# A change to a kernel

A Trainium2 kernel in raw Bass. Each change is traced through the code before it is run; then its result is given, and at the end why.

## The inputs

From the reference program:

~~~python
D_MODEL = 2048
BATCH = 1
SEQ = 256
DEPTH = 1
DEC_BATCH = 8
DEC_SEQ = 1
PAST_LEN = 256
PAGE_SIZE = 128
HEAD_DIM = 128
HEADS_PER_GROUP = 4
GROUPS = ((128, 1), (512, 4), (2048, 16))
N_GROUPS = len(GROUPS)
SUB_WIN = 128
ATT_W = HEADS_PER_GROUP * HEAD_DIM
ATT_SCALE = HEAD_DIM ** -0.5
D_CONV = D_MODEL // 2
CONV_W = 3
D_FF = 5632
ROPE_THETA = 10000.0
EPS = 1e-6
IN_SIZES = (D_CONV,) * 3 + (ATT_W,) * (3 * N_GROUPS) + (D_MODEL,) * 2
D_IN_PROJ = sum(IN_SIZES)
IN_SPLITS = tuple(int(s) for s in np.cumsum(IN_SIZES)[:-1])
kernel_name = 'hybrid_shortconv_dilated_swa_decoder_step'
_drawn_inputs = setup_inputs
def setup_inputs(seed: int = 0) -> dict:
    key = jax.random.key(seed)
    ks = jax.random.split(key, 20)
    f32 = jnp.float32
    def nrm(k, shape, scale):
        return jax.random.normal(k, shape, f32) * scale
    w_eff = [min(win, PAST_LEN) for win, _ in GROUPS]
    kv_shape = lambda w: (DEPTH, DEC_BATCH, w, 2, HEADS_PER_GROUP, HEAD_DIM)
    return {
        'x_prompt': nrm(ks[0], (BATCH, SEQ, D_MODEL), 1.0),
        'x_sample': nrm(ks[1], (DEC_BATCH, DEC_SEQ, D_MODEL), 1.0),
        'cache_kv_g1': nrm(ks[2], kv_shape(w_eff[0]), 1.0),
        'cache_kv_g2': nrm(ks[3], kv_shape(w_eff[1]), 1.0),
        'cache_kv_g3': nrm(ks[4], kv_shape(w_eff[2]), 1.0),
        'state_conv_mix': nrm(ks[5], (DEPTH, DEC_BATCH, CONV_W - 1, D_CONV), 1.0),
        'state_conv_ffn': nrm(ks[6], (DEPTH, DEC_BATCH, CONV_W - 1, D_FF), 1.0),
        'norm_mix': 1.0 + nrm(ks[7], (DEPTH, D_MODEL), 0.02),
        'w_in': nrm(ks[8], (DEPTH, D_MODEL, D_IN_PROJ), D_MODEL ** -0.5),
        'conv_mix_w': nrm(ks[9], (DEPTH, CONV_W, D_CONV), CONV_W ** -0.5),
        'w_conv_out': nrm(ks[10], (DEPTH, D_CONV, D_MODEL), D_CONV ** -0.5),
        'w_attn_out': nrm(ks[11], (DEPTH, ATT_W, D_MODEL), ATT_W ** -0.5),
        'w_out': nrm(ks[12], (DEPTH, D_MODEL, D_MODEL), D_MODEL ** -0.5),
        'norm_ffn': 1.0 + nrm(ks[13], (DEPTH, D_MODEL), 0.02),
        'w_ffn_in': nrm(ks[14], (DEPTH, D_MODEL, 2 * D_FF), D_MODEL ** -0.5),
        'ffn_conv_w': nrm(ks[15], (DEPTH, CONV_W, D_FF), CONV_W ** -0.5),
        'ffn_conv_b': nrm(ks[16], (DEPTH, D_FF), 0.01),
        'w_ffn_down': nrm(ks[17], (DEPTH, D_FF, D_MODEL), D_FF ** -0.5),
        'norm_final': 1.0 + nrm(ks[18], (D_MODEL,), 0.02),
    }
def setup_inputs(seed=0):
    import zlib
    import numpy as np
    out = dict(_drawn_inputs(seed))
    spreads = {}
    factors = {'norm_ffn': 2.869, 'ffn_conv_b': 8.0, 'norm_final': 2.818}
    for name, (base, spread) in spreads.items():
        noise = np.random.default_rng([zlib.crc32(name.encode()), seed]).standard_normal(out[name].shape)
        drawn = base * np.exp(spread * noise) if base else spread * noise
        out[name] = __import__('jax').numpy.asarray(drawn.astype(out[name].dtype))
    for name, factor in factors.items():
        out[name] = (out[name] * factor).astype(out[name].dtype)
    return out
~~~

## The kernel

This version passes the check below. Parts that the changes do not touch are left out, as marked.

~~~python
from contextlib import ExitStack
import numpy as np
import concourse.bass as bass
from concourse import mybir
F32 = mybir.dt.float32
F32R = mybir.dt.float32r
ALU = mybir.AluOpType
ACT = mybir.ActivationFunctionType
AX_X = mybir.AxisListType.X
P = 128
D_MODEL = 2048
D_CONV = 1024
D_FF = 5632
HEADS = 4
HEAD_DIM = 128
GROUPS = ((128, 1), (512, 4), (2048, 16))
NG = len(GROUPS)
assert all(d % 2 == 0 for _, d in GROUPS[1:])
SUB_WIN = 128
ATT_W = HEADS * HEAD_DIM
SEQ = 256
BATCH = 8
PAST = 256
T = SEQ + BATCH
ROW_PAIR = 576
# ... lines 26 to 28 left out
KT = D_MODEL // P
CT = D_CONV // P
FT = D_FF // P
# ... lines 32 to 34 left out
TILES = GW // P
N_MODEL, N_CONV, N_ATT = KT // 2, CT // 2, ATT_W // P // 2
# ... lines 37 to 51 left out
MIX_AT = {}
_c = 0
for _n, (_name, _j) in enumerate(WOVEN):
    MIX_AT[_name, _j] = (GROUP0["mix"] + _n, QUAD0["mix"] + _c // RING, _c % RING)
    _c += N_MODEL if _name == "gate_b" else N_ATT
assert QUAD0["mix"] + _c // RING == QUAD0["w_out"]
SAMPLE_ROWS = tuple(min(w, PAST) // d for w, d in GROUPS)
ROWS_A = SAMPLE_ROWS[0]
ROW_G2, ROW_OWN = SAMPLE_ROWS[1], SAMPLE_ROWS[1] + SAMPLE_ROWS[2]
ROWS_B = ROW_OWN + NG
# ... lines 62 to 69 stand in the diff
PAR_CW = 3 * KT
PAR_FW = PAR_CW + 3 * CT
PAR_FB = PAR_FW + 3 * FT
PAR_N = PAR_FB + FT
UNIT_KEYS = 2 * P + (NG - 1) * P
MASK_N = 2 * UNIT_KEYS
ST = 2 + 2 * BATCH
def trunk_program(nc, x_fm, w_in, w_conv_out, w_attn_out, w_out, w_ffn_in, w_ffn_down, params, rope_tab,
                  masks, ident_in, st_mix_in, st_ffn_in, caches, q_new, kv_new,
                  y_out, p_kv, s_kv, conv_state_out, ffn_state_out):
    with ExitStack() as ctx:
        def sem(name):
            return ctx.enter_context(nc.semaphore(name))
# ... lines 83 to 85 left out
        def place(name, shape, dt=F32, at=None):
            off = cursor[0] if at is None else at
            n = size[dt] * int(np.prod(shape[1:]))
            t = nc.alloc_sbuf_tensor_at(name, list(shape), dt, offset=off)
            if at is None:
                cursor[0] = off + -(-n // 32) * 32
            return t
        def place_rows(name, n):
            off = cursor[0] + (224 - cursor[0]) % 256
            cursor[0] = off + 4 * n * ROW_PAIR
            rows = nc.alloc_sbuf_tensor_at(name, [P, n, ROW_PAIR], F32R, offset=off)
            return rows[:, :, 0:T], rows[:, :, T:2 * T]
# ... lines 98 to 101 left out
        h_hi, h_lo = place_rows("h_rows", KT)
        rot_at = cursor[0]
# ... lines 104 to 107 left out
        part = place("part", [P, 2, T])
        par = place("par", [P, PAR_N])
        ident = place("ident", [P, P])
        ones = place("ones", [P, P])
# ... lines 112 to 123 left out
        r_tok = place("r_tok", [P, len(TOKENS)])
# ... lines 125 to 134 left out
        sq0 = place("sq0", [P, KT, T], at=zone + 4 * 12 * T)
# ... lines 136 to 140 left out
        prob = place("prob", [P, UNIT_KEYS], at=tmp_at)
        prob_t = place("prob_t", [P, UNIT_KEYS], at=tmp_at + 4 * UNIT_KEYS)
# ... lines 143 to 146 left out
        tap_tmp = place("tap_tmp", [P, FT, BATCH], at=cursor[0])
# ... lines 148 to 151 left out
        gate_a = place("gate_a", [P, KT, T])
        gate_b = place("gate_b", [P, KT, T])
# ... lines 154 to 156 left out
        k_a = place("k_a", [ROWS_A, 2, ATT_W], at=mix_at - 4 * KT * T)
        k_b = place("k_b", [ROWS_B, 2, ATT_W], at=mix_at - 4 * KT * T + 8 * ATT_W)
        q_a = place("q_a", [ROWS_A, 2, ATT_W], at=mix_at - 4 * KT * T + 16 * ATT_W)
        pt_a = place("pt_a", [ROWS_A, HEADS, BATCH * (STRIP + 1)])
        pt_b = place("pt_b", [ROWS_B, HEADS, BATCH * (STRIP + 1)])
        srows = place("srows", [P, HEAD_DIM], at=st_at)
        q_b = place("q_b", [ROWS_B, 2, ATT_W], at=rot_at)
        end_c = cursor[0]
        cursor[0] = mix_at
        t_hi = place("t_hi", [P, KT, T], F32R)
        t_lo = place("t_lo", [P, KT, T], F32R)
        tf = place("tf", [P, 2, TILES, T])
        sq = place("sq", [P, TILES, T])
        end_d = cursor[0]
        cursor[0] = zone
        f_hi, f_lo = place_rows("f_rows", TILES * PAIRS_A)
        fz = place("fz", [P, TILES, T + 2])
        fy = place("fy", [P, TILES, T])
# ... lines 175 to 186 stand in the diff
        half_landed, half_hi, half_lo = sem("half_landed"), sem("half_hi"), sem("half_lo")
        slots_free = sem("slots_free")
        tile_done = sem("tile_done")
        psum_free = sem("psum_free")
        x_landed = [sem(f"x_landed{i}") for i in range(KT // 2)]
        par_landed, rot_landed, mask_landed, ident_landed, st_landed = (
            sem("par_landed"), sem("rot_landed"), sem("mask_landed"), sem("ident_landed"), sem("st_landed"))
        last_squared = sem("last_squared")
        h_hi_ready, h_lo_ready, squared, part_ready = sem("h_hi_ready"), sem("h_lo_ready"), sem("squared"), sem("part_ready")
        four_summed, part_cleared = sem("four_summed"), sem("part_cleared")
        r_spread = sem("r_spread")
        sumsq_ready, ms_ready, r2_ready, r_ready = sem("sumsq_ready"), sem("ms_ready"), sem("r2_ready"), sem("r_ready")
        ones_ready, zpad_ready = sem("ones_ready"), sem("zpad_ready")
        rot_r_ready, swapped, rope_parts, roped = sem("rot_r_ready"), sem("swapped"), sem("rope_parts"), sem("roped")
        vt_done, vtok_ready = sem("vt_done"), sem("vtok_ready")
        scores_done, masked, negmax_ready, exp_ready, rsum_ready, prob_ready = (
            sem("scores_done"), sem("masked"), sem("negmax_ready"), sem("exp_ready"), sem("rsum_ready"), sem("prob_ready"))
        turned, prob_t_ready, head_done, att_f_ready, att_hi_ready, att_ready = (
            sem("turned"), sem("prob_t_ready"), sem("head_done"), sem("att_f_ready"), sem("att_hi_ready"), sem("att_ready"))
        tap2, tap1, conv_y, conv_yr, ab_hi_ready, ab_ready, z_kept = (
            sem("tap2"), sem("tap1"), sem("conv_y"), sem("conv_yr"), sem("ab_hi_ready"), sem("ab_ready"), sem("z_kept"))
        base_step, base_ready = sem("base_step"), sem("base_ready")
        gathered, srow_done, srow_ready, rows_sent, own_out = (
            sem("gathered"), sem("srow_done"), sem("srow_ready"), sem("rows_sent"), sem("own_out"))
        v_landed, kq_landed, prod_ready, scored = sem("v_landed"), sem("kq_landed"), sem("prod_ready"), sem("scored")
        sturned, snegated, smax_ready, sexp_ready, srsum_ready, sprob_ready, spt_done, spt_ready, shead_done = (
            sem("sturned"), sem("snegated"), sem("smax_ready"), sem("sexp_ready"), sem("srsum_ready"),
            sem("sprob_ready"), sem("spt_done"), sem("spt_ready"), sem("shead_done"))
        pt_zeroed, srows_ready, sturned_back = (
            sem("pt_zeroed"), sem("srows_ready"), sem("sturned_back"))
        satt_f, satt_hi, satt_ready = sem("satt_f"), sem("satt_hi"), sem("satt_ready")
        gate_a_ready, gate_b_ready = sem("gate_a_ready"), sem("gate_b_ready")
        mixed, t_hi_ready, t_ready, x_back = sem("mixed"), sem("t_hi_ready"), sem("t_ready"), sem("x_back")
# ... lines 220 to 226 stand in the diff
                eng.wait_ge(tile_done, (TILES - 1) * group + m + 1)
            else:
                eng.wait_ge(slots_free, 4 * quad + RING + n)
        def wait_taken(eng, group, m):
            eng.wait_ge(psum_free, TILES * group + TILES + m + 1)
        def held(eng):
            eng.sem_inc(holds, 1)
        def tiles(t, first, n=1):
            return t[:, bass.ds(first, n), :]
        def over_tiles(row, n=TILES):
            return row.unsqueeze(1).to_broadcast([P, n, T])
        def par_col(col):
            return par[:, bass.ds(col, 1)]
# ... lines 240 to 243 left out
        def _(sp):
            sp.dma_start(par[:, :], params).then_inc(par_landed, 16)
            def load(weights, k0, col, quad, s, wait=True):
                if wait:
                    sp.wait_ge(lo_ready, 4 * quad + s - RING + 1)
                    held(sp)
                src = weights[k0 * P:(k0 + 2) * P, bass.ds(col, GW)].rearrange("(k p) n -> p k n", p=P)
                sp.dma_start(raw[:, s % RING], src).then_inc(raw_landed[s % RING], 16)
# ... lines 252 to 255 left out
            for q in range(KT // 2):
                sp.dma_start(x_in[:, 2 * q:2 * q + 2, :], x_fm[:, 2 * q:2 * q + 2, :]).then_inc(x_landed[q], 16)
                if q == 0:
                    for k, landed in enumerate((half_landed, raw_landed[0])):
                        sp.dma_start(raw[:, 0, k], w_in[k * P:(k + 1) * P, qkv_col:qkv_col + GW]).then_inc(landed, 16)
# ... lines 261 to 264 left out
            with sp.Fori(1, 9) as i:
# ... lines 266 to 270 left out
            with sp.Fori(0, 4) as i:
                group(w_in, N_MODEL, GW * i + gate_col, 2 * i + QUAD0["gate_a"])
            with sp.Fori(0, 4) as i:
                group(w_conv_out, N_CONV, GW * i, i + QUAD0["conv_out"])
            for name, j in WOVEN:
                _, quad, s0 = MIX_AT[name, j]
# ... lines 277 to 280 left out
            with sp.Fori(0, 4) as i:
                group(w_out, N_MODEL, GW * i, 2 * i + QUAD0["w_out"])
            for half, pairs, n, first in (("a", PAIRS_A, N_DOWN_A, 0), ("b", PAIRS_B, N_DOWN_B, PAIRS_A)):
                with sp.Fori(0, pairs) as i:
                    group(w_ffn_in, N_MODEL, GW * i + (D_FF + GW * first), 4 * i + QUAD0["ffn_" + half])
                    group(w_ffn_in, N_MODEL, GW * i + GW * first, 4 * i + QUAD0["ffn_" + half], s0=N_MODEL)
                with sp.Fori(0, 2) as i:
# ... lines 288 to 297 stand in the diff
            sp.wait_ge(state_stored, 32)
        @block.scalar
        def _(act):
            def hi(quad, s):
                act.wait_ge(raw_landed[s % RING], 16 * quad + 16 * (s // RING + 1))
                act.wait_ge(slots_free, 4 * quad + s + 1)
                act.activation(w_hi[:, s % RING], raw[:, s % RING], ACT.Copy).then_inc(hi_ready, 1)
# ... lines 305 to 307 left out
            def split_rows(norm, src, first, par0, n=TILES):
                for m in range(n):
                    if norm:
                        wait_taken(act, first["group"], m)
                        held(act)
                    act.activation(tiles(h_hi, first["tile"] + m), tiles(src, first["tile"] + m), ACT.Copy,
                                   scale=par_col(first["tile"] + (par0 + m))).then_inc(h_hi_ready, 1)
            def inverse_root(norm):
                act.wait_ge(r2_ready, norm + 1)
                act.activation(r[:, :], r2[:, :], ACT.Sqrt).then_inc(r_ready, 1)
            act.wait_ge(ones_ready, 1)
            act.activation(small[:, 3, 0:1], ones[:, 0:1], ACT.Copy)
            act.wait_ge(par_landed, 16)
            for q in range(KT // 2):
                act.wait_ge(x_landed[q], 16)
                split_rows(0, x_in, {"tile": 2 * q}, PAR_G1, 2)
                if q == 0:
                    for k, landed, ready in ((0, half_landed, half_hi), (1, raw_landed[0], hi_ready)):
                        act.wait_ge(landed, 16)
                        act.activation(w_hi[:, 0, k], raw[:, 0, k], ACT.Copy).then_inc(ready, 1)
# ... lines 328 to 330 left out
            for q in range(4):
                hi(0, RING + 1 + q)
                act.activation(sq0[:, 4 * q:4 * q + 4, :], x_in[:, 4 * q:4 * q + 4, :], ACT.Square).then_inc(squared, 1)
            def rope_inputs(group, unit, wait):
                for m in range(TILES):
# ... lines 336 to 338 left out
                    act.activation(qraw[:, m, :], acc[:, m, 0:T], ACT.Copy).then_inc(psum_free, 1)
                wait_taken(act, group, TILES - 1)
                for dst, src in ((0, 64), (64, 0)):
                    act.activation(qswap[dst:dst + 64, :, :], qraw[src:src + 64, :, :], ACT.Copy).then_inc(swapped, 1)
# ... lines 343 to 363 left out
            for slot in range(6 * N_MODEL):
# ... lines 365 to 376 left out
                for j in range(2):
                    if slot == 24 * j + 17:
                        for m in range(TILES):
                            wait_taken(act, GROUP0["ucb"] + 3 * j + 1, m)
                            act.activation(yb[:, m, :], zb[:, m, 2:2 + T], ACT.Copy,
                                           scale=par_col(PAR_CW + 2 * CT + 4 * j + m)).then_inc(tap2, 1)
# ... lines 383 to 404 left out
            for out, rows, col in ((pt_a, ROWS_A, 512), (pt_b, ROWS_B, 544)):
                act.activation(out[:, :, :].rearrange("p h (b c) -> p h b c", b=BATCH)[:, :, :, 0],
                               side[0:rows, col:col + BATCH * HEADS].rearrange("p (b h) -> p h b", b=BATCH),
                               ACT.Copy).then_inc(spt_ready, 1)
            his(QUAD0["conv_out"], 2 * N_CONV, 4 * N_CONV)
            def mix_hi(j):
                act.wait_ge(mixed, j + 1)
                act.activation(t_hi[:, 4 * j:4 * j + 4, :], tf[:, j % 2], ACT.Copy).then_inc(t_hi_ready, 1)
# ... lines 413 to 421 left out
            def attn_out_group(j, begun):
                _, quad, s0 = MIX_AT["attn_out", j]
# ... lines 424 to 435 left out
            with fetched_loop(mybir.EngineType.Activation, 0, 4) as i:
                his(2 * i + QUAD0["w_out"], 0, N_MODEL)
                split_rows(1, x, {"tile": 4 * i, "group": i + GROUP0["w_out"]}, PAR_G2)
                act.wait_ge(part_ready, i + 4)
                held(act)
                act.activation(sq[:, :, :], tiles(x, 4 * i, 4), ACT.Square).then_inc(squared, 1)
            def ffn_pair(half, pair0, i, peeled):
# ... lines 443 to 448 left out
                for m in range(TILES):
                    wait_taken(act, g, m)
                    held(act)
                    act.activation(fy[:, m, :], fz[:, m, 2:2 + T], ACT.Identity, bias=par_col(4 * p + (PAR_FB + m)),
                                   scale=par_col(4 * p + (PAR_FW + 2 * FT + m))).then_inc(ftap2, 1)
# ... lines 454 to 459 left out
                act.activation(tiles(f_hi, 4 * i, 4), ff[:, :, :], ACT.Copy).then_inc(f_hi_ready, 1)
            ffn_pair("a", 0, 0, True)
            with fetched_loop(mybir.EngineType.Activation, 1, PAIRS_A) as i:
                ffn_pair("a", 0, i, False)
            with fetched_loop(mybir.EngineType.Activation, 0, 2) as i:
                his((2 * N_DOWN_A // RING) * i + QUAD0["down_a"], 0, 2 * N_DOWN_A)
# ... lines 466 to 475 stand in the diff
                his(quad, s0, s0 + N_DOWN_B - (AHEAD if j == 3 else 0))
# ... lines 477 to 492 stand in the diff
                dve.wait_ge(hi_ready, 4 * quad + s + 1)
                dve.tensor_tensor(w_lo[:, s % RING], raw[:, s % RING], w_hi[:, s % RING].bitcast(F32),
                                  ALU.subtract).then_inc(lo_ready, 1)
            def los(quad, s0, s1):
                for s in range(s0 + AHEAD, s1 + AHEAD):
# ... lines 498 to 503 left out
            def split_rows(src, tile, ready0, par0, n=TILES):
                for m in range(n):
                    dve.wait_ge(h_hi_ready, tile + (ready0 + m + 1))
                    dve.scalar_tensor_tensor(tiles(h_lo, tile + m), tiles(src, tile + m), par_col(tile + (par0 + m)),
                                             tiles(h_hi, tile + m).bitcast(F32), ALU.mult,
                                             ALU.subtract).then_inc(h_lo_ready, 1)
            def sum_squares(squares, norm, q):
                dve.wait_ge(squared, q + (4 * norm + 1))
                if norm or q:
                    dve.wait_ge(part_ready, q + 4 * norm)
                dve.tensor_reduce(part[:, 1, :], squares.rearrange("p m t -> p t m"), AX_X, ALU.add).then_inc(four_summed, 1)
                dve.wait_ge(four_summed, q + (4 * norm + 1))
                dve.tensor_tensor(part[:, 0, :], part[:, 0, :], part[:, 1, :], ALU.add).then_inc(part_ready, 1)
            def clear_sum(norm):
                dve.memset(part[:, 0, :], 0.0).then_inc(part_cleared, 1)
                dve.wait_ge(part_cleared, norm + 1)
            def row_factor(norm):
                dve.wait_ge(sumsq_ready, norm + 1)
                dve.tensor_scalar(r2[:, :], side[:, STATS:STATS + T], 1.0 / D_MODEL, EPS, ALU.mult,
                                  ALU.add).then_inc(ms_ready, 1)
# ... lines 524 to 527 left out
            for q in range(KT // 2):
                split_rows(x_in, 2 * q, 0, PAR_G1, 2)
                if q == 0:
                    for k, ready, done in ((0, half_hi, half_lo), (1, hi_ready, lo_ready)):
                        dve.wait_ge(ready, 1)
# ... lines 533 to 535 left out
            def rope(unit, first):
                out = tiles(qkv, first, 4)
                dve.wait_ge(swapped, 2 * unit + 2)
                dve.tensor_tensor(out, qraw[:, :, :], over_tiles(rot_r[:, 0, :]), ALU.mult).then_inc(rope_parts, 1)
                dve.tensor_tensor(qswap[:, :, :], qswap[:, :, :], over_tiles(rot_r[:, 1, :]), ALU.mult).then_inc(rope_parts, 1)
                dve.wait_ge(rope_parts, 2 * unit + 2)
                dve.tensor_tensor(out, out, qswap[:, :, :], ALU.add).then_inc(roped, 1)
# ... lines 543 to 681 left out
            dve.tensor_scalar(sprob[:, :], sprob[:, :], ssmall[:, 2:3], None, ALU.mult).then_inc(sprob_ready, 1)
# ... lines 683 to 685 left out
            def take_gate_b(j):
                g, quad, s0 = MIX_AT["gate_b", j]
                def take(m):
                    wait_tile(dve, g, quad, s0 + N_MODEL, m)
                    dve.tensor_tensor(gate_b[:, 4 * j + m, :], acc[:, m, 0:T], r[:, :], ALU.mult).then_inc(psum_free, 1)
                take_tiles(take, quad, s0 + N_MODEL - 1)
            def gate_b_los(j, first, last):
                _, quad, s0 = MIX_AT["gate_b", j]
                los(quad, s0 + first, s0 + last)
            def attn_out_group(j):
# ... lines 696 to 700 left out
                def take_mixed(m):
                    wait_tile(dve, g, quad, s0 + N_ATT, m)
                    dve.tensor_tensor(tf[:, j % 2, m, :], acc[:, m, 0:T], gate_b[:, 4 * j + m, :], ALU.mult).then_inc(psum_free, 1)
                take_tiles(take_mixed, quad, s0 + N_ATT - 1)
                wait_taken(dve, g, TILES - 1)
                dve.tensor_tensor(tf[:, j % 2], tf[:, j % 2], gate_a[:, 4 * j:4 * j + 4, :], ALU.add).then_inc(mixed, 1)
# ... lines 707 to 709 left out
            dve.tensor_copy(srows[:, :], side[:, 1024:1024 + HEAD_DIM]).then_inc(srows_ready, 1)
# ... lines 711 to 714 left out
            sout = side[:, 0:P].rearrange("p (h c) -> p h c", h=HEADS)[:, :, 0:BATCH]
# ... lines 716 to 718 left out
            dve.tensor_copy(att_hi[:, :, SEQ:T], satt).then_inc(satt_hi, 1)
            dve.wait_ge(satt_hi, 1)
            dve.tensor_tensor(att_lo[:, :, SEQ:T], satt, att_hi[:, :, SEQ:T].bitcast(F32), ALU.subtract).then_inc(satt_ready, 1)
# ... lines 722 to 728 left out
            take_gate_b(3)
            attn_out_group(2)
            attn_out_group(3)
            def add_to_x(tile, group, quad, n, last=False):
                def take(m):
# ... lines 734 to 740 stand in the diff
                take_tiles(take, quad, None if last else n - 1)
            dve.wait_ge(x_back, 16)
            clear_sum(1)
            with fetched_loop(mybir.EngineType.DVE, 0, 4) as i:
                los(2 * i + QUAD0["w_out"], 0, N_MODEL - 1)
                add_to_x(4 * i, i + GROUP0["w_out"], 2 * i + QUAD0["w_out"], N_MODEL)
                split_rows(x, 4 * i, KT, PAR_G2)
                sum_squares(sq[:, :, :], 1, i)
            def ffn_pair(half, pair0, i, peeled):
# ... lines 750 to 755 left out
                if peeled:
                    dve.wait_ge(r_ready, 2)
                else:
                    dve.wait_ge(fz_kept, 2 * p)
                def take_gate_group(m):
                    wait_tile(dve, g, quad, N_MODEL, m)
                    dve.tensor_tensor(fz[:, m, 2:2 + T], acc[:, m, 0:T], r[:, :], ALU.mult).then_inc(psum_free, 1)
                take_tiles(take_gate_group, quad, N_MODEL - 1)
                los(quad, N_MODEL, N_MODEL + 2)
                for m in range(TILES):
                    dve.wait_ge(ftap2, 4 * p + m + 1)
                    dve.scalar_tensor_tensor(fy[:, m, 0:SEQ], fz[:, m, 1:1 + SEQ], par_col(4 * p + (PAR_FW + FT + m)),
                                             fy[:, m, 0:SEQ], ALU.mult, ALU.add).then_inc(ftap1, 1)
                los(quad, N_MODEL + 2, N_MODEL + 3)
                for m in range(TILES):
                    dve.wait_ge(ftap1, 4 * p + m + 1)
                    dve.scalar_tensor_tensor(fy[:, m, 0:SEQ], fz[:, m, 0:SEQ], par_col(4 * p + (PAR_FW + m)),
                                             fy[:, m, 0:SEQ], ALU.mult, ALU.add).then_inc(fconv, 1)
                dve.tensor_tensor(fy[:, :, SEQ:T], fy[:, :, SEQ:T], tiles(base_ffn, 4 * p, 4), ALU.add).then_inc(fconv, 1)
                los(quad, N_MODEL + 3, N_MODEL + 5)
                dve.wait_ge(fsilu, p + 1)
                dve.tensor_tensor(fy[:, :, :], fy[:, :, :], over_tiles(r[:, :]), ALU.mult).then_inc(fscaled, 1)
                los(quad, N_MODEL + 5, 2 * N_MODEL - 1)
                dve.wait_ge(fscaled, p + 1)
                def take_up_group(m):
                    wait_tile(dve, g + 1, quad, 2 * N_MODEL, m)
                    dve.tensor_tensor(ff[:, m, :], acc[:, m, 0:T], fy[:, m, :], ALU.mult).then_inc(psum_free, 1)
# ... lines 783 to 800 left out
            for j in range(4):
                quad = QUAD0["down_b"] + (2 * N_DOWN_B // RING) * (j // 2)
                s0 = N_DOWN_B * (j % 2)
                los(quad, s0, s0 + N_DOWN_B - (AHEAD if j == 3 else 1))
                add_to_x(4 * j, GROUP0["down_b"] + j, quad, s0 + N_DOWN_B, last=j == 3)
                if j < 3:
                    sum_squares(fsq[:, :, :], 2, j)
            dve.wait_ge(sumsq_ready, 3)
            dve.tensor_scalar(r_tok[:, :], side[:, 0:3 * 512:512], 1.0 / D_MODEL, EPS, ALU.mult, ALU.add).then_inc(ms_ready, 1)
# ... lines 810 to 816 stand in the diff
        @block.tensor
        def _(pe):
            pe.sem_inc(slots_free, RING)
            pe.sem_inc(psum_free, TILES)
            def backwards(rows):
                return rows[:, ::-1]
            def chunk(quad, s, group, first, last, m_hi, m_lo, kt):
                pe.wait_ge(lo_ready, 4 * quad + s + 1)
                slot = s % RING
                for m in range(TILES):
                    if first:
# ... lines 828 to 830 left out
                    for k in range(2):
                        pe.matmul(out, w_hi[:, slot, k, cols], backwards(m_hi[:, kt + k, :]), start=first and k == 0, stop=False)
                        pe.matmul(out, w_hi[:, slot, k, cols], backwards(m_lo[:, kt + k, :]), start=False, stop=False)
                        mm = pe.matmul(out, w_lo[:, slot, k, cols], backwards(m_hi[:, kt + k, :]), start=False, stop=last and k == 1)
                    if last and m < TILES - 1:
                        mm.then_inc(tile_done, 1)
                mm.then_inc(slots_free, 1)
            def first_chunk():
                for k, done in enumerate((half_lo, lo_ready)):
                    pe.wait_ge(done, 1)
                    pe.wait_ge(h_lo_ready, k + 1)
                    for m in range(TILES):
# ... lines 843 to 847 left out
                        mm = pe.matmul(acc[:, m, 0:T], w_lo[:, 0, k, cols], h_hi[:, k, :], start=False, stop=False)
                mm.then_inc(slots_free, 1)
            def run(quad, group, n, m_hi, m_lo, s0=0, ready=None, counts=None):
                for s in range(n):
                    if ready is not None:
                        pe.wait_ge(ready, counts[s])
                    chunk(quad, s0 + s, group, s == 0, s == n - 1, m_hi, m_lo, 2 * s)
            def row_sums(norm):
                pe.wait_ge(part_ready, 4 * norm + 4)
                pe.matmul(side[:, STATS:STATS + T], ones[:, :], part[:, 0, :], start=True, stop=True).then_inc(sumsq_ready, 1)
            def h_run(quad, group, s0=0, norm=0, stats=None, stats_at=6, start=0):
                for s in range(start, N_MODEL):
                    pe.wait_ge(h_lo_ready, KT * norm + 2 * s + 2)
# ... lines 861 to 875 left out
            def turn_values(g):
                for qt in range(2):
# ... lines 878 to 880 left out
                    for h in range(HEADS):
                        mm = pe.transpose(side[:, 512 * bank + P * h:512 * bank + P * (h + 1)],
                                          qkv[:, 12 * g + 8 + h, key_tile(g, qt)], ident[:, :])
                    mm.then_inc(vt_done, 1)
            def scores(u):
# ... lines 886 to 891 left out
                for g in range(NG):
                    keys, first, n = (slice(0, SEQ), 0, SEQ) if g == 0 else (odd, P * (g + 1), P)
                    mm = pe.matmul(side[:, SCORES + first:SCORES + first + n],
                                   qkv[:, 12 * g + h, odd], qkv[:, 12 * g + 4 + h, keys], start=True, stop=True)
                mm.then_inc(scores_done, 1)
            def turn_probs(u):
# ... lines 898 to 902 left out
                for b in range(UNIT_KEYS // P):
                    mm = pe.transpose(side[:, TURNED + P * b:TURNED + P * (b + 1)], prob[:, P * b:P * (b + 1)], ident[:, :])
                mm.then_inc(turned, 1)
            def head_out(u):
# ... lines 907 to 909 left out
                for b, (g, kb) in enumerate(blocks):
                    mm = pe.matmul(side[:, HEAD_OUT:HEAD_OUT + P],
# ... lines 912 to 915 left out
            for slot in range(6 * N_MODEL):
# ... lines 917 to 920 left out
                if slot == NG + 1:
                    pe.wait_ge(gathered, 3)
                    pe.wait_ge(vtok_ready, 2 * (NG - 1))
                    for a in range(3):
                        mm = pe.transpose(side[0:NG * HEADS * BATCH, 1024 + HEAD_DIM * a:1024 + HEAD_DIM * (a + 1)],
# ... lines 926 to 944 left out
            pe.transpose(side[0:nbh, 0:ROWS_A], sc_a[:, :], ident[0:ROWS_A, 0:ROWS_A]).then_inc(sturned, 1)
            pe.transpose(side[0:nbh, ROWS_A:SAMPLE_KEYS], sc_b[:, :], ident[0:ROWS_B, 0:ROWS_B]).then_inc(sturned, 1)
            conv_group(1)
            pe.wait_ge(sprob_ready, 1)
            pe.transpose(side[0:ROWS_A, 512:512 + nbh], sprob[:, 0:ROWS_A], ident[0:nbh, 0:nbh]).then_inc(spt_done, 1)
            pe.transpose(side[0:ROWS_B, 544:544 + nbh], sprob[:, ROWS_A:SAMPLE_KEYS], ident[0:nbh, 0:nbh]).then_inc(spt_done, 1)
# ... lines 951 to 954 left out
            for b in range(BATCH):
                for n, (pt, v) in enumerate(((pt_a, v_a), (pt_b, v_b))):
                    for h in range(HEADS):
                        mm = pe.matmul(side[STRIP * h:STRIP * (h + 1), 1024:1024 + HEAD_DIM],
                                       pt[:, h, STRIP * b:STRIP * (b + 1)], v[:, b, HEAD_DIM * h:HEAD_DIM * (h + 1)],
                                       start=b + n == 0, stop=b + n == BATCH)
            mm.then_inc(shead_done, 1)
# ... lines 962 to 969 left out
            pe.transpose(side[:, 0:P], srows[:, :], ident[:, :]).then_inc(sturned_back, 1)
# ... lines 971 to 979 left out
            for i in range(0, 4):
                run(2 * i + QUAD0["w_out"], i + GROUP0["w_out"], N_MODEL, t_hi, t_lo,
                    ready=t_ready, counts=[s // 2 + 1 for s in range(N_MODEL)])
# ... lines 983 to 986 left out
            def down(half, i, n, pair0):
                quad = (2 * n // RING) * i + QUAD0["down_" + half]
                for k in range(2):
                    run(quad, 2 * i + (k + GROUP0["down_" + half]), n, f_hi, f_lo, s0=n * k,
                        ready=f_ready, counts=[pair0 + s // 2 + 1 for s in range(n)])
            ffn_pair("a", 0, stats=1)
            for i in range(1, PAIRS_A):
                ffn_pair("a", i)
            for i in range(0, 2):
                down("a", i, N_DOWN_A, 0)
            for i in range(0, PAIRS_B):
# ... lines 998 to 1018 stand in the diff
            pool.memset(zb[:, :, 0:2], 0.0).then_inc(zpad_ready, 1)
            pool.wait_ge(x_landed[-1], 16)
            pool.dma_start(rot[:, :, :], rope_tab).then_inc(rot_landed, 16)
            pool.dma_start(ident[:, :], ident_in).then_inc(ident_landed, 16)
            pool.dma_start(mask[:, :], masks).then_inc(mask_landed, 16)
            pool.dma_start(st_mix[:, :, :, :], st_mix_in).then_inc(st_landed, 16)
            pool.dma_start(st_ffn[:, :, :, :], st_ffn_in).then_inc(st_landed, 16)
            def copy_cache(b):
                for (w, _), src, dst in zip(GROUPS, caches, s_kv):
                    n = (min(w, PAST) - 1) * 2 * ATT_W
                    flat = [t.rearrange("b w n -> b (w n)") for t in (src, dst)]
                    pool.dma_start(flat[1][bass.ds(b, 1), 0:n].rearrange("b (a n) -> (b a) n", a=64),
                                   flat[0][bass.ds(b, 1), 2 * ATT_W:2 * ATT_W + n].rearrange("b (a n) -> (b a) n", a=64)
# ... lines 1032 to 1034 left out
            for n, (state, out, tiles_n, col) in enumerate(((st_mix, base_mix, CT, PAR_CW), (st_ffn, base_ffn, FT, PAR_FW))):
                w0, w1 = (par[:, col + k * tiles_n:col + (k + 1) * tiles_n].unsqueeze(2).to_broadcast([P, tiles_n, BATCH])
                          for k in range(2))
                pool.tensor_tensor(out[:, :, :], state[:, 0], w0, ALU.mult).then_inc(base_step, 1)
                if n:
                    pool.wait_ge(base_ready, n)
                pool.tensor_tensor(tap_tmp[:, 0:tiles_n, :], state[:, 1], w1, ALU.mult).then_inc(base_step, 1)
                pool.wait_ge(base_step, 2 * n + 2)
                pool.tensor_tensor(out[:, :, :], out[:, :, :], tap_tmp[:, 0:tiles_n, :], ALU.add).then_inc(base_ready, 1)
# ... lines 1044 to 1051 left out
            for a in range(3):
                src = qkv[:, :, SEQ:T].rearrange("p (g a h) b -> p a g h b", g=NG, a=3)[:, a]
                pool.tensor_copy(sgath[:, a, :].rearrange("p (g h b) -> p g h b", g=NG, h=HEADS), src).then_inc(gathered, 1)
            for g in range(NG):
                n = min(GROUPS[g][0], SEQ)
                pool.dma_start(p_kv[g].rearrange("c d t -> d c t"), qkv[:, 12 * g + 4:12 * g + 12, SEQ - n:SEQ]).then_inc(kv_stored, 16)
            pool.wait_ge(srow_ready, 1)
            for g in range(NG):
                rows = slice(HEADS * BATCH * g, HEADS * BATCH * (g + 1))
                pool.dma_start(q_new[g].rearrange("b h d -> h b d"), srow[rows, 0, :]).then_inc(rows_sent, 16)
                for a in range(2):
                    pool.dma_start(kv_new[g, :, a].rearrange("b h d -> h b d"), srow[rows, 1 + a, :]).then_inc(rows_sent, 16)
# ... lines 1064 to 1067 left out
            for j in range(2):
                wait_taken(pool, GROUP0["ucb"] + 3 * j + 1, TILES - 1)
                pool.tensor_copy(keep_mix[:, 4 * j:4 * j + 4, 0:2], zb[:, :, SEQ:SEQ + 2]).then_inc(z_kept, 1)
                pool.tensor_copy(keep_mix[:, 4 * j:4 * j + 4, 2 + BATCH:ST], zb[:, :, 2 + SEQ:2 + T]).then_inc(z_kept, 1)
# ... lines 1072 to 1114 left out
            def keep_ffn_state(p, group):
                wait_taken(pool, group, TILES - 1)
                pool.tensor_copy(keep_ffn[:, bass.ds(4 * p, 4), 0:2], fz[:, :, SEQ:SEQ + 2]).then_inc(fz_kept, 1)
                pool.tensor_copy(keep_ffn[:, bass.ds(4 * p, 4), 2 + BATCH:ST], fz[:, :, 2 + SEQ:2 + T]).then_inc(fz_kept, 1)
            with pool.Fori(0, PAIRS_A) as i:
                keep_ffn_state(i, 2 * i + GROUP0["ffn_a"])
                copy_cache(i + 2)
            with pool.Fori(0, PAIRS_B) as i:
# ... lines 1123 to 1128 stand in the diff
    pos = np.concatenate([np.arange(SEQ), np.full(BATCH, PAST)]).astype(np.float32)
    ang = (inv[:, None] * pos[None, :]).astype(np.float64)
    cos, sin = np.cos(ang), np.sin(ang)
    return np.stack([np.concatenate([cos, cos]), np.concatenate([-sin, sin])], axis=1).astype(np.float32)
def mask_table():
    out = []
    for odd in range(2):
        q = np.arange(odd, SEQ, 2)[:, None]
        for g, (_, d) in enumerate(GROUPS):
            k = np.arange(SEQ)[None, :] if g == 0 else np.arange(odd, SEQ, 2)[None, :]
# ... lines 1139 to 1142 left out
def kernel(**inputs):
# ... lines 1144 to 1150 left out
    fed = {
# ... lines 1152 to 1156 left out
        "rope_tab": rope_table(), "masks": mask_table(), "ident": np.eye(P, dtype=np.float32),
# ... lines 1158 to 1168 left out
    y = dram("y_out", (P, KT, T))
    p_kv = [dram(f"p_kv{g}", (2 * HEADS, HEAD_DIM, min(w, SEQ))) for g, (w, _) in enumerate(GROUPS)]
    s_kv = [dram(f"s_kv{g}", (BATCH, min(w, PAST), 2 * ATT_W)) for g, (w, _) in enumerate(GROUPS)]
# ... lines 1172 to 1181 left out
    rows = token_rows(got["y_out"])
# ... lines 1183 to 1193 left out
~~~

## The check

Each version is built for the chip and then run in the instruction-level simulator with its race detector on. The run must end, and the outputs must be finite and agree with the reference within bounds. A version can fail by a data race, a semaphore race, a deadlock, NaN or inf, wrong values, a read of memory that it has not written, or a refusal by the build. The simulator fills memory that was never written with NaN and refuses most reads of bytes that still belong to an earlier tile. The race detector takes semaphore waits and drains, with what follows from them, as order. Queue order serves between TensorE's matmuls and transposes, except in the row-tile case below; on another engine it does not order a compute instruction's write after an earlier compute instruction's read, whatever the distance. It also counts as data races, when nothing orders them, two engines on one PSUM bank and 32-partition quadrant, reads included; two matmuls from different row tiles of one tiling mode into one bank and quadrant; and two Pool instructions in which different Q7 cores both read or both write the same 16 partitions, the cores being counted from each operand's start partition. A wait on an engine's compute instruction covers its earlier compute instructions. Most reads of SBUF or PSUM bytes last written under another tensor's name are refused, padding included.

## Change 1, to the kernel above

~~~diff
--- before.py
+++ after.py
@@ -62,8 +62,11 @@
 SAMPLE_KEYS = ROWS_A + ROWS_B
 STRIP = P // HEADS
 SCORE, EXP, NORM, TURN, OUT = 5, 6, 7, 9, 11
-OUT_PIECES = ((0, 1), (1, 3), (3, 6), (6, 10), (10, 14), (14, 16))
-TOKENS = ((0, 0), (P, 0), (T - P, 2 * P - (T - P)))
+DVE_PIECES = ((3, 4), (4, 6), (6, 9), (9, 13), (13, 16))
+POOL_PIECES = ((0, 1), (1, 2), (2, 3))
+STORES = (("dve", 0), ("dve", 1), ("pool", 0), ("pool", 1), ("dve", 2), ("pool", 2), ("dve", 3), ("dve", 4))
+TOKENS = ((0, P), (P, P), (SEQ, BATCH))
+FSQ_ROW = (1, 2, 3, 0)
 STATS_CHUNK = N_MODEL + 2
 WARM_UP = 12
 PAR_G1, PAR_G2, PAR_GF = 0, KT, 2 * KT
@@ -175,12 +178,13 @@
         ff = place("ff", [P, TILES, T])
         fsq = place("fsq", [P, TILES, T])
         yg = place("yg", [P, KT, T], at=h_at)
+        r_wide = place("r_wide", [P, len(TOKENS), P], at=rot_at)
         end_e = cursor[0]
         assert max(end_b, end_c, end_d, end_e) <= nc.sbuf_usable_end, (end_b, end_c, end_d, end_e, nc.sbuf_usable_end)
         acc = ctx.enter_context(nc.psum_tensor("acc", [P, TILES, 512], F32))
         side = ctx.enter_context(nc.psum_tensor("side", [P, 4 * 512], F32))
         SCORES, TURNED, HEAD_OUT = 0, 2 * 512, 3 * 512 + 256
-        STATS = 3 * 512
+        STATS, STATS_2 = 3 * 512, 512
         holds = sem("holds")
         raw_landed = [sem(f"raw_landed{i}") for i in range(RING)]
         hi_ready, lo_ready = sem("hi_ready"), sem("lo_ready")
@@ -220,7 +224,7 @@
         fz_kept, ftap2, ftap1, fconv, fsilu, fscaled, f_hi_ready, f_ready = (
             sem("fz_kept"), sem("ftap2"), sem("ftap1"), sem("fconv"), sem("fsilu"), sem("fscaled"),
             sem("f_hi_ready"), sem("f_ready"))
-        yg_ready, y_ready = sem("yg_ready"), sem("y_ready")
+        yg_ready, y_ready, y_pool_ready, factor_ready = sem("yg_ready"), sem("y_ready"), sem("y_pool_ready"), sem("factor_ready")
         kv_stored, cache_copied, state_stored, y_stored = sem("kv_stored"), sem("cache_copied"), sem("state_stored"), sem("y_stored")
         def wait_tile(eng, group, quad, n, m):
             if m < TILES - 1:
@@ -288,10 +292,11 @@
                     quad = (2 * n // RING) * i + QUAD0["down_" + half]
                     group(w_ffn_down, n, 2 * GW * i, quad, k0=TILES * first)
                     group(w_ffn_down, n, 2 * GW * i + GW, quad, s0=n, k0=TILES * first)
-            for n, (q0, q1) in enumerate(OUT_PIECES):
-                sp.wait_ge(y_ready, n + 1)
+            for by, n in STORES:
+                ready, (q0, q1) = (y_ready, DVE_PIECES[n]) if by == "dve" else (y_pool_ready, POOL_PIECES[n])
+                sp.wait_ge(ready, n + 1)
                 sp.dma_start(y_out[:, q0:q1, :], yg[:, q0:q1, :]).then_inc(y_stored, 16)
-            sp.wait_ge(y_stored, 16 * len(OUT_PIECES))
+            sp.wait_ge(y_stored, 16 * len(STORES))
             sp.wait_ge(kv_stored, 16 * NG)
             sp.wait_ge(own_out, 16 * NG)
             sp.wait_ge(cache_copied, 16 * NG * BATCH)
@@ -466,10 +471,9 @@
             with fetched_loop(mybir.EngineType.Activation, 0, PAIRS_B) as i:
                 ffn_pair("b", PAIRS_A, i, False)
             act.activation(small[:, 3, 0:1], ones[:, 0:1], ACT.Sqrt)
-            def scale_rows(j):
-                for m in range(TILES):
-                    act.activation(yg[:, 4 * j + m, :], x[:, 4 * j + m, :], ACT.Copy,
-                                   scale=par_col(PAR_GF + 4 * j + m)).then_inc(yg_ready, 1)
+            def scale_rows(first, n):
+                for q in range(first, first + n):
+                    act.activation(yg[:, q, :], x[:, q, :], ACT.Copy, scale=par_col(PAR_GF + q)).then_inc(yg_ready, 1)
             for j in range(4):
                 quad = QUAD0["down_b"] + (2 * N_DOWN_B // RING) * (j // 2)
                 s0 = N_DOWN_B * (j % 2)
@@ -477,16 +481,17 @@
                 act.wait_ge(part_ready, 8 + j)
                 for m in range(TILES):
                     wait_taken(act, GROUP0["down_b"] + j, m)
-                    sq_m = act.activation(fsq[:, m, :], x[:, 4 * j + m, :], ACT.Square)
+                    sq_m = act.activation(fsq[:, FSQ_ROW[m], :], x[:, 4 * j + m, :], ACT.Square)
                     if j == 3:
                         sq_m.then_inc(last_squared, 1)
                     elif m == TILES - 1:
                         sq_m.then_inc(squared, 1)
-                if j < 3:
-                    scale_rows(j)
+                scale_rows(4 * j, TILES if j < 3 else 3)
             act.wait_ge(r2_ready, 3)
-            act.activation(r_tok[:, :], r_tok[:, :], ACT.Sqrt).then_inc(r_ready, 1)
-            scale_rows(3)
+            act.activation(r_wide[:, :, :], r_tok[:, :].unsqueeze(2).to_broadcast([P, len(TOKENS), P]), ACT.Sqrt).then_inc(r_ready, 1)
+            scale_rows(KT - 1, 1)
+            act.wait_ge(r_spread, 2)
+            act.activation(r[:, :], side[:, STATS_2:STATS_2 + T], ACT.Copy).then_inc(factor_ready, 1)
         @block.vector
         def _(dve):
             def lo(quad, s):
@@ -734,7 +739,7 @@
                     if last and m == 2:
                         dve.wait_ge(last_squared, 1)
                         dve.wait_ge(part_ready, 11)
-                        dve.tensor_tensor(part[:, 0, :], part[:, 0, :], fsq[:, 0, :], ALU.add).then_inc(part_ready, 1)
+                        dve.tensor_tensor(part[:, 0, :], part[:, 0, :], fsq[:, FSQ_ROW[0], :], ALU.add).then_inc(part_ready, 1)
                     wait_tile(dve, group, quad, n, m)
                     dve.tensor_tensor(tiles(x, tile + m), acc[:, m:m + 1, 0:T], tiles(x, tile + m),
                                       ALU.add).then_inc(psum_free, 1)
@@ -810,7 +815,7 @@
             dve.wait_ge(ms_ready, 3)
             dve.reciprocal(r_tok[:, :], r_tok[:, :]).then_inc(r2_ready, 1)
             dve.wait_ge(r_spread, 1)
-            for q0, q1 in OUT_PIECES:
+            for q0, q1 in DVE_PIECES:
                 dve.wait_ge(yg_ready, q1)
                 dve.tensor_tensor(yg[:, q0:q1, :], yg[:, q0:q1, :], over_tiles(side[:, STATS:STATS + T], q1 - q0),
                                   ALU.mult).then_inc(y_ready, 1)
@@ -998,21 +1003,23 @@
                 ffn_pair("b", i)
             for i in range(0, 2):
                 down("b", i, N_DOWN_B, PAIRS_A)
-            def token_sums(squares, first=False, last=False):
-                for c, (t0, _) in enumerate(TOKENS):
-                    mm = pe.matmul(side[:, 512 * c:512 * c + 1], squares[:, t0:t0 + P], ones[:, 0:1], start=first, stop=last)
+            def token_sums(flat, row, first=False, last=False):
+                for c, (t0, n) in enumerate(TOKENS):
+                    rows = P if first or last else n
+                    mm = pe.matmul(side[0:rows, 512 * c:512 * c + 1], flat[:, row * T + t0:row * T + t0 + rows], ones[:, 0:1],
+                                   start=first, stop=last)
                 return mm
             pe.wait_ge(part_ready, 12)
-            token_sums(part[:, 0, :], first=True)
+            token_sums(part[:, :, :].rearrange("p a t -> p (a t)"), 0, first=True)
             for m in range(1, TILES):
                 pe.wait_ge(last_squared, m + 1)
-                mm = token_sums(fsq[:, m, :], last=m == TILES - 1)
+                mm = token_sums(fsq[:, :, :].rearrange("p a t -> p (a t)"), FSQ_ROW[m], last=m == TILES - 1)
             mm.then_inc(sumsq_ready, 1)
             pe.wait_ge(r_ready, 3)
-            for c, (t0, skip) in enumerate(TOKENS):
-                mm = pe.matmul(side[:, STATS + t0 + skip:STATS + t0 + P], r_tok[:, c:c + 1].to_broadcast([P, P]), ident[:, skip:P],
-                               start=True, stop=True)
-            mm.then_inc(r_spread, 1)
+            for at in (STATS, STATS_2):
+                for c, (t0, n) in enumerate(TOKENS):
+                    mm = pe.matmul(side[:, at + t0:at + t0 + n], r_wide[:, c, :], ident[:, 0:n], start=True, stop=True)
+                mm.then_inc(r_spread, 1)
         @block.gpsimd
         def _(pool):
             pool.memset(ones[:, :], 1.0).then_inc(ones_ready, 1)
@@ -1123,6 +1130,10 @@
                 keep_ffn_state(i + PAIRS_A, 2 * i + GROUP0["ffn_b"])
             pool.wait_ge(fz_kept, 2 * (PAIRS_A + PAIRS_B))
             pool.dma_start(ffn_state_out, keep_ffn[:, :, :]).then_inc(state_stored, 16)
+            pool.wait_ge(factor_ready, 1)
+            for q0, q1 in POOL_PIECES:
+                pool.wait_ge(yg_ready, q1)
+                pool.tensor_tensor(yg[:, q0, :], yg[:, q0, :], r[:, :], ALU.mult).then_inc(y_pool_ready, 1)
 def rope_table():
     half = HEAD_DIM // 2
     inv = (np.float32(THETA) ** (-np.arange(half, dtype=np.float32) / half)).astype(np.float32)
~~~

### Trace

1. The diff, in order.
   - Constants: `OUT_PIECES` is replaced by `DVE_PIECES`, `POOL_PIECES` and `STORES`. `TOKENS` becomes (start, count). `FSQ_ROW` is new.
   - Placement: `r_wide` [P,3,128] F32 at `rot_at`; `STATS_2` = 512 in `side`.
   - Semaphores: `y_pool_ready` and `factor_ready` are added.
   - SP: eight stores instead of six, with a new final count.
   - ScalarE: `scale_rows(first, n)`, permuted `fsq` rows, three of the last four tiles scaled earlier, Sqrt into `r_wide`, and a copy of bank 1 into `r`.
   - VectorE: adds `fsq` row `FSQ_ROW[0]`, and loops over `DVE_PIECES`.
   - TensorE: `token_sums` on flattened rows; the spread is made twice.
   - Pool: three multiplies into `yg`.

2. Coverage of y. VectorE takes 3, 4-5, 6-8, 9-12 and 13-15; Pool takes 0, 1 and 2. Together that is each of the 16 tiles once. `STORES` names dve 0..4 and pool 0..2, each in rising order, so the waits `n + 1` rise on each semaphore. Eight stores give 128 on `y_stored`, and the wait is 16*8 = 128. Only the total is waited for, so the Trainium skill's warning about partial counts on a shared DMA semaphore does not bite.

3. Permuted `fsq`. For j < 3 all four rows are written (1,2,3,0), and `sum_squares` reduces over all four, so order does not matter. For j = 3 the writes follow `part_ready` 8+3 = 11, which the j = 2 sum raises after reading `fsq`. Row 1 holds m=0; VectorE adds `fsq[:, FSQ_ROW[0], :]` after `last_squared` 1, which is m=0's increment. TensorE then waits 2, 3, 4 and uses rows 2, 3, 0. These match m = 1, 2, 3.

4. Does the flattened slice leave its row or the tensor? First call: row 0 of `part`, third piece, columns 256..383 of 528. That takes 8 true tokens, then `part[:, 1, 0:120]`. Those bytes were written by the tensor_reduce under the name `part`, and `part_ready` 12 covers VectorE's earlier instructions. Middle call m=1: 2*264+256 = 784..791, n = 8. m=2: 3*264+256 = 1048..1055, the exact end of 1056. Last call m=3: row 0, columns 256..383, so the overrun is `fsq` row 1, columns 0..119. That is m=0's square, covered by `last_squared` 4. Putting m=3 in row 0 is what keeps this overrun inside the tensor. Nothing unwritten is read.

5. Accumulation with unequal heights. Bank 2, column 1024: the start matmul writes 128 partitions and sets the bit in all four quadrants. The middle ones add to partitions 0..7, and the last adds to 128 partitions. By the Trainium skill's PSUM page a matmul without the first flag adds where the bit is set, so rows 0..7 get all four parts. Could rows 8..127 spoil anything? They hold sums of squares, finite and nonnegative; EPS is added before the reciprocal, so the square root is finite. Each piece has its own bank (0, 1, 2), so no start flag clears another group. Every matmul has K = 128, so there is a single row tile.

6. Statistics chain. `sumsq_ready` 3, then the tensor_scalar into `r_tok`, `ms_ready` 3, the reciprocal, `r2_ready` 3. ScalarE takes Sqrt over `r_tok[:, :].unsqueeze(2).to_broadcast([P, 3, P])`: a step-0 input of shape [128,3,128], matching `r_wide`. It raises `r_ready` to 3, for which TensorE waits.

7. `r_wide` bytes. It is 3*128*4 = 1536 bytes at `rot_at`. `q_b` already lies there with 2*512*4 = 4096 bytes, so the new tensor stays within a range given up in the sample phase. `yg` takes 16*1056 = 16896 bytes of the 16*576*4 = 36864 before `rot_at`, so the two do not meet. The placements in lines 104 to 107 are unprinted; the `q_b` overlay bounds what they can hold live. TensorE reads `r_wide` only after the write under that name. Old readers of the bytes on VectorE lie well behind the waits of step 6 through the norm-2 chain.

8. Spread values. out[m,j] = sum over k of `r_wide[k,c,m]*ident[k,j]`, which is the factor of token t0+j. Pieces write 128, 128 and 8 columns: 1536..1799 in bank 3 and 512..775 in bank 1, neither crossing a bank. A later start clears bits and not data, so the earlier columns stand. The junk rows of piece 2 are finite and meet zeros in `ident`.

9. Can the second spread collide in PSUM? VectorE leaves on `r_spread` 1 and reads bank 3 while TensorE writes bank 1: different banks. ScalarE reads bank 1 after `r_spread` 2, when TensorE's writes are complete. VectorE stays on bank 3. Its old read of column 512 in bank 1 precedes `r2_ready` 3, hence the rewrite.

10. Overwriting `r`. VectorE last reads it in the FFN pairs (`fz` and `fy` multiplies). ScalarE writes it after `r_spread` 2, which follows `r_ready` 3, which follows VectorE's later reciprocal. A wait covers the engine's earlier instructions, so write-after-read closes. Pool reads `r` after `factor_ready` 1.

11. Earlier scaling of tiles 12 to 14. Their x rows are final once `wait_taken` for m = 0..3 has passed. The `yg` bytes alias the h rows; TensorE's last reads of those came in the FFN, before `down_b`, whose taken tiles prove TensorE passed them. `yg_ready` climbs 12, 15, then 16 from tile 15, before ScalarE waits on `r_spread`. VectorE's last wait of 16 is therefore met with no cycle.

12. Pool multiplies. Operands are two [128,264] F32 SBUF tensors and an SBUF output: no PSUM, legal for that engine. Each waits `yg_ready` 1, 2, 3, so its ScalarE write is complete. All start at partition 0, so each core keeps its own 16 partitions, and the three tiles are disjoint. VectorE touches tiles 3 and up. SP reads each after `y_pool_ready`. Pool's preceding work waits only on `fz_kept` and FFN progress, so it reaches these.

13. Weighing. The riskiest access is the 128-wide stationary slice that runs 120 columns past its row; `part_ready` 12, `last_squared` 4 and the `FSQ_ROW` placement close it. Next is the reuse of `rot_at`, partly unprinted but bounded by `q_b`. No printed line leads to a fault, so the forecast is that the run ends with correct values.

Verdict before the run: it passes the check (chance of passing: 86 in 100).

### Result

The version passed the check. It also gave the right result on a Trainium2 chip.

## Why change 1 passed

A near version failed with a data race:

~~~text
PsumBankConflict: PSUM bank conflict (core 0): DVE READ(side) and the earlier Activation READ(side) both use PSUM bank 7, partitions 0-31, and nothing orders them: the earlier instruction is Activation instruction #733 and engine DVE is only synchronized with Activation instructions through #731.
Prior Instruction I-3254 : ACT Activation wait:S[r_spread]>=1 out=[dt.float32@r_54_set:[[264, 128], [1, 264]]] in=[dt.float32@side_set+1536:[[2048, 128], [1, 264]], 0, 1, 0] func=ActivationFunctionType.Copy  update:S[factor_ready]++1
[cut]
~~~

From that version to this one:

~~~diff
--- before.py
+++ after.py
@@ -185,5 +185,5 @@
         side = ctx.enter_context(nc.psum_tensor("side", [P, 4 * 512], F32))
         SCORES, TURNED, HEAD_OUT = 0, 2 * 512, 3 * 512 + 256
-        STATS = 3 * 512
+        STATS, STATS_2 = 3 * 512, 512
         holds = sem("holds")
         raw_landed = [sem(f"raw_landed{i}") for i in range(RING)]
@@ -491,6 +491,6 @@
             act.activation(r_wide[:, :, :], r_tok[:, :].unsqueeze(2).to_broadcast([P, len(TOKENS), P]), ACT.Sqrt).then_inc(r_ready, 1)
             scale_rows(KT - 1, 1)
-            act.wait_ge(r_spread, 1)
-            act.activation(r[:, :], side[:, STATS:STATS + T], ACT.Copy).then_inc(factor_ready, 1)
+            act.wait_ge(r_spread, 2)
+            act.activation(r[:, :], side[:, STATS_2:STATS_2 + T], ACT.Copy).then_inc(factor_ready, 1)
         @block.vector
         def _(dve):
@@ -1017,7 +1017,8 @@
             mm.then_inc(sumsq_ready, 1)
             pe.wait_ge(r_ready, 3)
-            for c, (t0, n) in enumerate(TOKENS):
-                mm = pe.matmul(side[:, STATS + t0:STATS + t0 + n], r_wide[:, c, :], ident[:, 0:n], start=True, stop=True)
-            mm.then_inc(r_spread, 1)
+            for at in (STATS, STATS_2):
+                for c, (t0, n) in enumerate(TOKENS):
+                    mm = pe.matmul(side[:, at + t0:at + t0 + n], r_wide[:, c, :], ident[:, 0:n], start=True, stop=True)
+                mm.then_inc(r_spread, 1)
         @block.gpsimd
         def _(pool):
~~~

The change gives the row factor two readers at once: VectorE multiplies its `yg` pieces by `side[:, STATS:STATS + T]`, and ScalarE copies the factor into `r` for Pool, which has no access to PSUM. Both readers depend on TensorE, and nothing orders them against each other.

In the near version ScalarE also read `side[:, STATS:STATS + T]` after `act.wait_ge(r_spread, 1)`. The message shows that read, `side_set+1536` with 264 columns, against a VectorE read of `side` in PSUM bank 7, partitions 0-31. The VectorE instruction is cut off; it is likely one of the `DVE_PIECES` multiplies. The deciding rule is in the check and in the Trainium skill's PSUM page: two engines on one bank and quadrant collide, reads included.

This version spreads the factor twice. `STATS, STATS_2 = 3 * 512, 512` puts the copies in different banks of `side`; ScalarE waits for `r_spread` 2 and reads columns 512..775, while VectorE leaves at 1 and reads 1536..1799. TensorE's second spread writes only the other bank, so it does not meet VectorE's reads either. VectorE's earlier read of column 512 into `r_tok` precedes `r2_ready` 3, `r_ready` 3 and so the rewrite.

The trace in hindsight. The forecast was right, and step 9 decided it: VectorE stays on the bank at 1536 while TensorE writes, and ScalarE later reads, the bank at 512. The step names each access but does not say outright that two reads of one bank would also be a fault.

Step 13 ranks the 120-column overrun as riskiest; the near version broke instead at the paired factor reads, which step 9 had closed. The overrun's counts recompute correctly: columns 256..383 of `part`, and 120 columns of `fsq` row 1.

Step 7 rests partly on the unprinted placements in lines 104 to 107. The simulator pass settles that doubt for the simulator, and the right result on the chip agrees.

To carry over. When a change adds a second engine as reader of a PSUM result, check that the two reads are ordered or lie in different banks or quadrants, since unordered reads alone collide; if a copy is made in another bank, also check that bank's earlier readers.
